# A change to a kernel

A Trainium2 kernel in raw Bass. Each change is traced through the code before it is run; then its result is given, and at the end why.

## The inputs

From the reference program:

~~~python
D_MODEL = 1024
BATCH = 1
SEQ = 1024
DEPTH = 2
DEC_BATCH = 8
DEC_SEQ = 1
PAST_LEN = 8192
PAGE_SIZE = 128
D_LRU = D_MODEL // 2
LRU_HEADS = 8
LRU_HD = D_LRU // LRU_HEADS
LRU_C = 8.0
CONV_W = 4
RET_HEADS = 4
RET_DK = D_MODEL // 16
RET_DV = 2 * RET_DK
D_RET = RET_HEADS * RET_DV
ROPE_BASE = 10000.0
SSD_HD = 64
D_SSD = D_MODEL // 2
SSD_HEADS = D_SSD // SSD_HD
SSD_GROUPS = 2
SSD_DSTATE = 128
SSD_CONV_DIM = D_SSD + 2 * SSD_GROUPS * SSD_DSTATE
D_MIX = D_LRU + D_RET + D_SSD
IN_SIZES = (D_LRU, D_LRU, RET_HEADS * RET_DK, RET_HEADS * RET_DK, D_RET, D_RET, D_SSD, SSD_CONV_DIM, SSD_HEADS)
D_IN = 2 * D_LRU + 2 * RET_HEADS * RET_DK + 2 * D_RET + D_SSD + SSD_CONV_DIM + SSD_HEADS
CHUNK = 128
D_FF = 128 * ((8 * D_MODEL // 3 + 127) // 128)
FFN_CONV_W = 3
EPS = 1e-6
kernel_name = 'hybrid_lru_retention_ssd_convffn_step'
~~~

The reference program's inputs, by name, type and shape:

~~~text
x_prompt: float32 [1, 1024, 1024]
x_sample: float32 [8, 1, 1024]
state_lru_conv: float32 [2, 8, 3, 512]
state_lru_h: float32 [2, 8, 512]
state_ret: float32 [2, 8, 4, 64, 128]
state_ssd_conv: float32 [2, 8, 3, 1024]
state_ssd: float32 [2, 8, 8, 64, 128]
state_ffn_conv: float32 [2, 8, 2, 2816]
norm_mix_g: float32 [2, 1024]
w_in: float32 [2, 1024, 4104]
lru_conv_w: float32 [2, 4, 512]
lru_conv_b: float32 [2, 512]
lru_wr: float32 [2, 8, 64, 64]
lru_br: float32 [2, 512]
lru_wi: float32 [2, 8, 64, 64]
lru_bi: float32 [2, 512]
lru_lambda: float32 [2, 512]
ret_norm_g: float32 [2, 4, 128]
ssd_conv_w: float32 [2, 4, 1024]
ssd_conv_b: float32 [2, 1024]
ssd_dt_bias: float32 [2, 8]
ssd_a_log: float32 [2, 8]
ssd_d: float32 [2, 8]
ssd_norm_g: float32 [2, 512]
w_out: float32 [2, 1536, 1024]
norm_ffn_g: float32 [2, 1024]
ffn_w_up: float32 [2, 1024, 5632]
ffn_conv_w: float32 [2, 3, 2816]
ffn_conv_b: float32 [2, 2816]
ffn_w_down: float32 [2, 2816, 1024]
norm_final_g: float32 [1024]
~~~

## The kernel

This version passes the check below. Parts that the changes do not touch are left out, as marked.

~~~python
from contextlib import ExitStack
import numpy as np
import concourse.bass as bass
from concourse import mybir
ALU = mybir.AluOpType
ACT = mybir.ActivationFunctionType
F32 = mybir.dt.float32
F32R = mybir.dt.float32r
AX_X = mybir.AxisListType.X
P = 128
D_MODEL, SEQ, DEPTH, DEC = 1024, 1024, 2, 8
PAST_LEN = 8192
T = SEQ + DEC
NG = 3
TG = T // NG
KD = D_MODEL // P
CHUNK = 128
NCH = SEQ // CHUNK
# ... lines 19 to 25 left out
EPS = 1e-6
# ... lines 27 to 32 left out
FIRST_ENTRIES, PER_BLOCK, LAST_ENTRIES = 8, 18, 22
# ... lines 34 to 91 left out
    for ms, points in zip(DURING, POINTS):
# ... lines 93 to 95 left out
        at, upto, done = {}, 0.0, 0.0
# ... lines 97 to 110 left out
        for point, _ in points:
# ... lines 112 to 119 left out
LOOPED = FB - 2
ENTRIES = FIRST_ENTRIES + PER_BLOCK * LOOPED + LAST_ENTRIES
PIECES = FIRST_ENTRIES + 22 * LOOPED + 26
DOWNS = KD * LOOPED + 12
# ... lines 124 to 129 left out
        self.nc, self.ctx, self.before = nc, ctx, before
        self.sems, self.count, self.at, self.delta = {}, {}, {}, {}
        self.loops, self.turns = [], {}
    def sem(self, kind):
        if kind not in self.sems:
            self.sems[kind] = self.ctx.enter_context(self.nc.semaphore(kind))
        return self.sems[kind]
    def on(self, kind, key=None, n=1):
        self.count[kind] = self.count.get(kind, 0) + n
        self.at[kind, key] = (self.count[kind], [x for x, _ in self.loops])
        return self.sem(kind), n
    def loop(self, name, turns, var):
        return _Loop(self, name, turns, var)
    def value(self, kind, key, last=False):
        src = self.before or self
        if (kind, key) not in src.at:
# ... lines 146 to 154 left out
    def after(self, kind, key=None):
        return self.sem(kind), self.value(kind, key)
class Line:
    def __init__(self, sg, kind):
        self.sg, self.kind, self.n = sg, kind, 0
    def step(self):
        self.n += 1
        return self.sg.on(self.kind, self.n)
    def last(self):
        return self.sg.after(self.kind, self.n)
def pick(tile, base, blk, stride, off, n=1):
    if isinstance(blk, int):
        at = base + blk * stride + off
# ... lines 168 to 185 left out
def build(nc, io, ctx, before):
    sg = Signals(nc, ctx, before)
    def sb(name, shape, dt=F32):
        return ctx.enter_context(nc.sbuf_tensor("sb_" + name, shape, dt))
    x = sb("x", [P, KD, T])
    w_raw = sb("w_raw", [P, 2, 1024])
    w_hi = sb("w_hi", [P, 2, 1024], F32R)
    w_lo = sb("w_lo", [P, 2, 1024], F32R)
# ... lines 194 to 197 left out
    rstd = sb("rstd", [P, T])
    raw = sb("raw", [P, 2, T + 3])
    par = sb("par", [P, NPAR])
    gains = sb("gains", [P, (2 * DEPTH + 1) * KD])
    ident = sb("ident", [P, P])[:]
    ones = sb("ones", [P, P])
    gf = sb("gf", [P, KD])
    small = sb("small", [P, 64])
    rt = sb("rt", [P, NCH + 1])
# ... lines 207 to 212 stand in the diff
        pt = mx("pt", [P, 6, T])
        h_hi = mx("h_hi", [P, KD, T], F32R)
        ch = mx("ch", [P, 3584])
        ev = mx("ev", [P, 2, T])
# ... lines 217 to 226 left out
    fpt = sb("fpt", [P, 2, T])
    rawx = sb("rawx", [P, 1024])
    wsum = sb("wsum", [P, 512])
    tab = sb("tab", [P, T])
    ps = ctx.enter_context(nc.psum_tensor("ps", [P, 8, 512], F32))
# ... lines 232 to 261 left out
    def g3(ap):
        return ap.rearrange("p (g n) -> p g n", g=NG)
# ... lines 264 to 268 left out
    M0 = 2
    LAST_IN = RING["in", INS[-1], NG - 1]
    def xt(u):
        return pt[:, 2:4, :] if u in (2, 4) else xt2[:]
    def values_ready(u):
        r = RING["in", TILE0[UNITS[u]] + 3, NG - 1]
        return sg.after(f"p_free{r % NB}", r)
    def Y(u):
        if u == 4:
            return h_hi[:, KD - 2:KD, :], h_lo[:, KD - 2:KD, :]
# ... lines 279 to 284 stand in the diff
        return ap.rearrange("p (g n) -> p g n", g=2)
    def pair_bank(b):
# ... lines 287 to 291 left out
    def w_place(t, e):
        r = e % 3
        return t[:, r // 2, 512 * (r % 2):512 * (r % 2) + 512]
# ... lines 295 to 300 left out
        sem, n = sg.sem(f"f_raw{f % 3}"), 16 * (f // 3 + 1)
# ... lines 302 to 308 left out
    def seen(kind, layer, b, n, ahead=0):
        per, first, step = STEPS[kind]
# ... lines 311 to 318 left out
    def d_freed(layer, b, n):
        if isinstance(b, int):
            return sg.sem("d_free"), layer * DOWNS + (b * KD + n + M0)
        return sg.sem("d_free"), layer * DOWNS + b * KD + (n + M0)
# ... lines 323 to 330 left out
    def h_cols(t, k, g):
        at = (I1 if k < 4 else I2) * 4 * H + (k % 4) * H
        if g == 0:
            return flat(t)[:, at:at + TG]
        if g == 2:
            return flat(t)[:, at + 4 * H + 2 * TG - H:at + 5 * H]
        step = 4 * H - TG
        return flat(t)[:, at + TG:at + TG + 2 * step].rearrange("p (a n) -> p a n", a=2)[:, :, 0:TG // 2]
    def h_row(t, k):
        i = I1 if k < 4 else I2
        return t[:, i:i + 2, k % 4, :]
    y2_hi = p_hi[:, I7].rearrange("p k n -> p (k n)").rearrange("p (j n) -> p j n", j=2)
# ... lines 343 to 351 stand in the diff
    block = ctx.enter_context(nc.Block())
    @block.sync
    def _(sp):
        def step():
            sp.sem_inc(sg.sem("sync_steps"), 1)
        sp.dma_start(w_raw[:, 0, :], io["w"][0]).then_inc(sg.sem("w_raw0"), 16)
        sp.dma_start(gains[:], io["gains"]).then_inc(*sg.on("gains_loaded", None, 16))
# ... lines 359 to 362 left out
        sp.dma_start(ident, io["con"][:, 0:P]).then_inc(*sg.on("ident_loaded", None, 16))
# ... lines 364 to 367 left out
        with sp.Fori(0, DEPTH) as layer, sg.loop("layer", DEPTH, layer):
# ... lines 369 to 374 left out
            def more(upto):
                while fill[0] < min(upto, MIXS):
                    weights(fill[0])
# ... lines 378 to 386 stand in the diff
                step()
                sp.dma_start(io["proj"][i], ev[:, EV[i], :]).then_inc(*sg.on(f"ev_stored{EV[i]}", i, 16))
# ... lines 389 to 614 left out
            sp.dma_start(w_raw[:, 1, :], io["w"][layer * SLOTS + (SLOTS + 1)]).then_inc(sg.sem("w_raw1"), 16)
            for j in range(2):
                sp.wait_ge(sg.sem(f"ffn_stored{j}"), layer * (16 * FB) + 16 * FB)
# ... lines 618 to 628 stand in the diff
        for kind in ("old_rows", "small_stored", "rows_stored", "ffn_stored0", "ffn_stored1", "y_stored0", "y_stored1"):
            sp.wait_ge(sg.sem(kind), (before or sg).count.get(kind, 16))
            step()
    @block.gpsimd
    def _(pool):
        pool.wait_ge(*sg.after("ones_ready"))
        pool.nop().then_inc(sg.sem("w_split_done"), FREE)
        def hi_of(o, a, cols):
            nc.gpsimd.tensor_tensor(o, a, ones[:, 0:1].to_broadcast([P, cols]), ALU.mult).then_inc(sg.sem("w_hi_done"), 1)
# ... lines 638 to 640 left out
        with pool.Fori(0, DEPTH) as layer, sg.loop("layer", DEPTH, layer):
            with pool.Fori(0, PAIRS - 1) as i, sg.loop("split", PAIRS - 1, i):
                for q in range(2):
# ... lines 644 to 647 left out
                    lo_of(w_lo[:, q, :], w_raw[:, q, :], w_hi[:, q, :]).then_inc(sg.sem("w_split_done"), 1)
            def lo(b, e, src):
                r = e if b is None else e + 2
                pool.wait_ge(*seen("f_hi", layer, b, e + 1))
                lo_of(w_place(w_lo, r), src, w_place(w_hi, r)).then_inc(sg.sem("f_lo"), 1)
            def los_done(b, e):
                pool.wait_ge(*seen("f_lo", layer, b, e))
            def sums_done(b, n):
# ... lines 656 to 693 left out
            def split_half(q, h, n):
# ... lines 695 to 697 left out
                return lo_of(w_lo[:, q, s], w_raw[:, q, s], w_hi[:, q, s])
# ... lines 699 to 701 left out
            pool.wait_ge(*seen("f_done", layer, LOOPED, turn(19)))
            split_half(0, 0, 2)
            pool.wait_ge(*seen("f_done", layer, LOOPED, turn(20)))
# ... lines 705 to 710 stand in the diff
        behind = []
        def weights_done():
            if behind:
                q, r = behind.pop()
                pe.wait_ge(*sg.after("p_ready", r))
                pe.nop().then_inc(sg.sem(f"w_used{q}"), 1)
        def three(o, wh, wl, ah, al, first, last):
            mm(o, wh, ah, start=first, stop=False)
            mm(o, wh, al, start=False, stop=False)
            return mm(o, wl, ah, start=False, stop=last)
# ... lines 721 to 724 left out
        def bank(r):
# ... lines 726 to 730 left out
        def in_piece(p):
            _, i, g = p
# ... lines 733 to 744 left out
        def out_piece(p):
            _, u, mo, g = p
# ... lines 747 to 753 left out
            yh, yl = Y(u)
# ... lines 755 to 761 left out
        def first_out_pieces(u, pieces):
# ... lines 763 to 766 left out
            yh, yl = Y(u)
# ... lines 768 to 782 left out
        def fin_piece(p):
            _, mo, g = p
# ... lines 785 to 789 left out
            for k in range(4):
                yh, yl = Y(4 + k // 2)
# ... lines 792 to 805 left out
        def token_sums(key, freed=None):
            for c in range(NCH + 1):
                s = slice(c * CHUNK, min((c + 1) * CHUNK, T))
                ins = mm(ps[0:s.stop - s.start, 7, c:c + 1], rstd[:, s], ones[:, 0:1], start=True, stop=True)
                if c == 0 and freed:
                    ins.then_inc(sg.sem(freed), 1)
            ins.then_inc(*sg.on("tok_sum", key))
# ... lines 813 to 873 left out
        def decode_s(u):
            for w in range(2):
                for h in range(4):
                    v = tok[0:8, w, 56 + 4 * u + h:57 + 4 * u + h].to_broadcast([8, 64])
                    c0, r0 = 256 + 16 * w + 8 * (h // 2), 64 * (h % 2)
# ... lines 879 to 929 left out
        def gates(u, j):
            pe.wait_ge(*sg.after("conv_done", (u, j)))
            for g in range(NG):
# ... lines 933 to 937 left out
                else:
                    pe.wait_ge(*sg.after("sig", (u - 1, 2 * NG + n - 2)))
# ... lines 940 to 947 left out
        for _ in range(20):
            mm(ps[:, 3, 0:128], ones[:], ones[:], start=True, stop=True)
        with pe.Fori(0, DEPTH) as layer, sg.loop("layer", DEPTH, layer):
            def tile_k(bank0, q, k, last):
                w = slice(k * P, (k + 1) * P)
                return three_wide(ps[:, bank0:bank0 + 3, :], w_hi[:, q, w], w_lo[:, q, w], h_hi[:, k, :], h_lo[:, k, :],
                                  k == 0, last)
            slot_ready(0)
            pe.wait_ge(sg.sem("d_free"), layer * DOWNS + (M0 - 1))
            for k in range(5):
                pe.wait_ge(sg.sem("h_split"), layer * KD + (k + 1))
                tile_k(4, 0, k, False)
            slot_ready(1)
# ... lines 961 to 979 stand in the diff
                for g, (c0, n) in enumerate(DT):
# ... lines 981 to 990 stand in the diff
            for c in range(NCH + 1):
                g, n = c // 3, min(CHUNK, T - c * CHUNK)
                q = slice(32 * g, 32 * g + 8)
                o = ps[0:n, 4 + g, 8 * (c % 3):8 * (c % 3) + 8]
                ins = mm(o, dtT[q, c % 3 * CHUNK:c % 3 * CHUNK + n], ident[q, 32 * g:32 * g + 8], start=True, stop=True)
# ... lines 996 to 998 left out
            for u in range(2):
                at = PLAN[u]
                if u == 1:
                    pe.wait_ge(*sg.after("da_ready"))
                    pe.wait_ge(*sg.after("sig", (0, 2 * NG - 1)))
                    mm(ps[:, 7, 128:192], C("causal", 0, 128), tok[:, 1, 0:64], start=True, stop=True)
                    mm(ps[:, 7, 192:256], ones[:], tok[:, 1, 0:64], start=True, stop=True).then_inc(*sg.on("cum_done"))
                run(at["pre"])
                if u == 1:
                    pe.wait_ge(*sg.after("cum_copied"))
                    mm(ps[0:64, 6, 0:128], tok[:, 2, 0:64], ident, start=True, stop=True).then_inc(*sg.on("cumT_done"))
# ... lines 1010 to 1034 left out
            def entry_ready(b, e):
                pe.wait_ge(*seen("f_lo", layer, b, e + 1))
            def product(b, bank0, e, panel):
                r = e + 2
                wh, wl = w_place(w_hi, r), w_place(w_lo, r)
# ... lines 1040 to 1046 left out
                ins.then_inc(sg.sem("f_done"), 1)
            def plain_tile(j):
# ... lines 1049 to 1051 left out
                for k in range(KD):
# ... lines 1053 to 1063 left out
                    if k % 4 == 3:
                        ins.then_inc(sg.sem("f_done"), 1)
                    if j == 1 and k == 3:
                        spread_rstd("ffn")
            def up_pair(b, pair):
# ... lines 1069 to 1073 left out
                else:
                    pe.wait_ge(*d_freed(layer, b, -1))
# ... lines 1076 to 1079 left out
                else:
                    pe.wait_ge(*seen("f_ev", layer, b, 0))
                    pe.wait_ge(*d_freed(layer, b, 0))
# ... lines 1083 to 1094 left out
            def down_piece(b, p, e, at, ys):
                if p < 2:
                    pe.wait_ge(*seen("f_ev", layer, b, 13 + p))
                else:
                    pe.wait_ge(*d_freed(layer, b, p - 1))
                wh, wl = w_place(w_hi, e + 2), w_place(w_lo, e + 2)
                n = 2 * len(ys)
                for k in range(n):
                    w = slice((at + k) * P, (at + k + 1) * P)
# ... lines 1104 to 1109 stand in the diff
                pe.wait_ge(*sg.after(f"p_free{b_}", last))
            token_sums("ffn")
            for j in range(1, 4):
                plain_tile(j)
            with pe.Fori(0, LOOPED) as b, sg.loop("ffn", LOOPED, b):
# ... lines 1115 to 1117 left out
                for p in range(KD):
                    if p % 2 == 0:
                        entry_ready(b, 14 + p // 2)
                    down_piece(b, p, 14 + p // 2, 2 * (p % 2), [Yf(False)])
# ... lines 1122 to 1124 left out
            for p in range(KD):
                if p == 4:
                    pe.wait_ge(*seen("f_split", layer, LOOPED, 2))
# ... lines 1128 to 1153 stand in the diff
        line = Line(sg, "act_line")
        def gain(m, g):
            return gains[:, g * KD + m:g * KD + m + 1] if isinstance(g, int) else gains[:, bass.ds(g * KD + m, 1)]
        def square(m, key):
            if m >= 2:
                act.wait_ge(*sg.after("sq_used", (key, m - 2)))
# ... lines 1160 to 1169 stand in the diff
            af(rt[:], rt[:], ACT.Sqrt).then_inc(*sg.on("tok_root", key))
        def root_table(u):
            af(small[:, 8 + u:9 + u], ones[:, 0:1], ACT.Sqrt)
        def y_free(u):
            if u == 4:
                act.wait_ge(*sg.after("p_ready", LAST_IN))
            elif u == 5:
                act.wait_ge(*sg.after("p_ready", RING["out", 3, KD - 1, NG - 1]))
            elif u > 0:
                act.wait_ge(*sg.after("p_ready", RING["out", u - 1, KD - 1, NG - 1]))
# ... lines 1180 to 1190 left out
        def tap_s(u, j):
# ... lines 1192 to 1196 left out
            af(tile, raw[:, j % 2, 3:T + 3], ACT.Identity, bias=A("ssd_b", t),
               scale=A("ssd_w", 4 * t + 3)).then_inc(*sg.on("tap", (u, j)))
        def tap_l(u, j):
            t = 2 * u + j
            act.wait_ge(*sg.after(f"raw_loaded{j}", (u, j)))
            af(pt[:, XC[u] + j, :], raw[:, j, 3:T + 3], ACT.Identity, bias=A("lru_b", t),
               scale=A("lru_w", 4 * t + 3)).then_inc(*sg.on("tap", (u, j)))
# ... lines 1204 to 1242 left out
        def widen_values(u):
            act.wait_ge(*sg.after("rope_done", u))
            act.wait_ge(*values_ready(u))
            for h in range(2):
                wide = raw[:, 1, 0:1024].rearrange("p (b h n) -> p b h n", b=DEC, h=2)[:, :, h, :]
# ... lines 1248 to 1257 left out
        def tail(u):
            act.wait_ge(*sg.after("sy_ready", u))
            if u < 4:
                act.wait_ge(*line.last())
                af(junk[0:8, :], ps[0:8, 6, 0:256], ACT.Square, accum_out=ss[0:8, 8:9]).then_inc(*sg.on("ss_done", u))
# ... lines 1263 to 1270 left out
            af(rr[:, 0:n], rr[:, 0:n], ACT.Sqrt).then_inc(*sg.on("rr_root", u))
# ... lines 1272 to 1275 left out
            yh, _ = Y(u)
# ... lines 1277 to 1282 left out
            for j in range(2):
                act.wait_ge(*sg.after("turned", (u, j)))
                af(yh[:, j, 0:SEQ].rearrange("p (a n) -> p a n", a=2), ps[:, 4 + 2 * j:6 + 2 * j, :], ACT.Identity,
                   scale=g[:, j:j + 1]).then_inc(*sg.on("y_hi", (u, j)))
# ... lines 1287 to 1295 left out
        af(rgc[:, 0, 0:1], ones[:, 0:1], ACT.Square)
        act.wait_ge(sg.sem("w_raw0"), 16)
        af(w_hi[:, 0, :], w_raw[:, 0, :], ACT.Identity).then_inc(*sg.on("first_hi", 0))
        act.wait_ge(*sg.after("gains_loaded"))
        for m in range(KD):
            if m == 5:
# ... lines 1302 to 1311 stand in the diff
            af(rgc[:, :, 1], rgc[:, :, 0], ACT.Exp, scale=-1.0).then_inc(*sg.on("lam_exp"))
# ... lines 1313 to 1323 stand in the diff
                q = slice(32 * g, 32 * g + 8)
                ins = af(dtT[q, 0:n], ps[q, 3, 0:n], ACT.Identity)
            ins.then_inc(*sg.on("dt_taken"))
            act.wait_ge(*sg.after("tok_spread", "mix"))
            af(rstd[:, 512:1024], ps[:, 3, :], ACT.Identity).then_inc(*sg.on("rstd_half"))
# ... lines 1329 to 1333 left out
            af(tok[:, 3, :], tok[:, 3, :], ACT.Exp, scale=-1.0).then_inc(*sg.on("dt_exp"))
            for u in range(2):
                if u == 1:
# ... lines 1337 to 1343 left out
                    af(tok[0:64, 3:5, 0:64], ps[0:64, 6, 0:128].rearrange("p (a n) -> p a n", a=2),
                       ACT.Identity).then_inc(*sg.on("cumT_ready"))
                    act.wait_ge(*sg.after("small_stored", (0, 1)))
                    act.wait_ge(*sg.after("y_split", 0))
                for j in range(2):
                    t = 2 * u + j
                    for g in range(NG):
# ... lines 1351 to 1354 left out
                        af(pt[:, 4 + j, gc(g)], ps[:, b0 + 1, 0:TG], ACT.Sigmoid,
                           bias=A("bi", t)).then_inc(*sg.on("sig", (u, n)))
# ... lines 1357 to 1359 left out
                act.wait_ge(*sg.after("sig", (u, 2 * NG - 1)))
                for j in range(2):
                    t = 2 * u + j
                    af((T0, T1)[j], pt[:, RG[u] + j, :], ACT.Tanh, scale=rgc[:, t, 3:4]).then_inc(*sg.on("tanh", (u, j)))
                    act.wait_ge(*sg.after("tanh", (u, j)))
                    af(pt[:, RG[u] + j, :], pt[:, RG[u] + j, :], ACT.Exp,
                       scale=rgc[:, t, 4:5]).then_inc(*sg.on("r_exp", (u, j)))
                    act.wait_ge(*sg.after("r_exp", (u, j)))
                    act.wait_ge(*sg.after("gated", (u, j)))
                    af(pt[:, XC[u] + j, :], pt[:, RG[u] + j, :], ACT.Square).then_inc(*sg.on("r_square", (u, j)))
# ... lines 1370 to 1428 left out
            def hi_row(m):
                af(h_row(p_hi, m), x[:, m, :].rearrange("p (a n) -> p a n", a=2), ACT.Identity,
                   scale=gf[:, m:m + 1]).then_inc(*sg.on("pn_hi", ("h", m)))
# ... lines 1432 to 1503 left out
            def tap(b, blk, tag, j):
                act.wait_ge(*seen("f_gate", layer, b, j + 1))
                wt = A_dyn(blk, j)
                af(fpt[:, j, :], raw[:, j, 2:T + 2], ACT.Identity, bias=wt[3],
                   scale=wt[2]).then_inc(*sg.on("ffn_tap", (tag, j)))
# ... lines 1509 to 1532 left out
            def next_block(b):
                for e in range(3):
                    hi(b, e, 1)
                act.wait_ge(*seen("f_done", layer, b, 0, 1))
# ... lines 1537 to 1554 left out
            act.wait_ge(*seen("f_done", layer, None, 1))
# ... lines 1556 to 1576 left out
            def next_tile(m):
                act.wait_ge(*d_freed(layer, LOOPED, 5 + m))
                refresh(m, layer * 2 + 2, "next")
            next_tile(0)
            hi(LOOPED, 19)
            next_tile(1)
            next_tile(2)
# ... lines 1584 to 1592 stand in the diff
        line = Line(sg, "dve_line")
        stt = v.scalar_tensor_tensor
        def add_square(m, key):
            dve.wait_ge(*sg.after("sq_tile", (key, m)))
            if m == 0:
                v.tensor_copy(rstd[:], ev[:, 0, :]).then_inc(*sg.on("sq_used", (key, 0)))
# ... lines 1599 to 1604 stand in the diff
        def part(m, g, key):
            dve.wait_ge(*sg.after("h_hi", (key, m)))
            gp = gains[:, bass.ds(g * KD + m, 1)] if not isinstance(g, int) else gains[:, g * KD + m:g * KD + m + 1]
            stt(h_lo[:, m, :], x[:, m, :], gp, h_hi[:, m, :].bitcast(F32),
                ALU.mult, ALU.subtract).then_inc(sg.sem("h_split"), 1)
        def token_norm(key, sums):
            dve.wait_ge(*sg.after("tok_sum", key))
            v.tensor_scalar(rt[:, 0:NCH], sums[:, 0:NCH], 1.0 / D_MODEL, EPS, ALU.mult, ALU.add)
            v.tensor_scalar(rt[0:DEC, NCH:NCH + 1], sums[0:DEC, NCH:NCH + 1], 1.0 / D_MODEL, EPS, ALU.mult,
                            ALU.add).then_inc(*sg.on("tok_ms", key))
            dve.wait_ge(*sg.after("tok_root", key))
            v.reciprocal(rt[:], rt[:]).then_inc(*sg.on("tok_rstd", key))
        def take_rstd():
            dve.wait_ge(*sg.after("tok_spread", "mix"))
            v.tensor_copy(rstd[:, 0:512], ps[:, 7, :])
            dve.wait_ge(*sg.after("rstd_half"))
            v.tensor_copy(rstd[:, SEQ:T], ps[:, 4, 400:408]).then_inc(*sg.on("rstd_ready", "mix"))
            dve.wait_ge(*sg.after("rstd_ready", "mix"))
        def evict(p):
# ... lines 1624 to 1626 left out
            if p[0] == "in":
                _, i, g = p
# ... lines 1629 to 1637 left out
                v.tensor_tensor(into, o, rstd[:, gc(g)], ALU.mult).then_inc(*sg.on(f"p_free{r % NB}", r))
            else:
                mo, g = p[-2:]
                v.tensor_tensor(x[:, mo, gc(g)], o, x[:, mo, gc(g)], ALU.add).then_inc(*sg.on(f"p_free{r % NB}", r))
# ... lines 1642 to 1671 left out
        def rope_cos(u, j):
# ... lines 1673 to 1679 left out
            stt(raw[:, j, 0:T], raw[:, j, 0:T], sc, T1, ALU.mult, ALU.mult)
        def rope_sin(u, j):
            sc = 1.0 if j == 0 else RET_DK ** -0.5
            stt(pt[:, j, :], pt[:, j, :], sc, T0, ALU.mult, ALU.mult).then_inc(*line.step())
        def rope_sum(u, j):
            dve.wait_ge(*line.last())
            ins = v.tensor_tensor(pt[:, j, :], pt[:, j, :], raw[:, j, 0:T], ALU.add)
# ... lines 1687 to 1694 stand in the diff
            rope_sum(u, j)
        def masked_queries(u):
            v.memset(qm, 0.0).then_inc(*line.step())
            dve.wait_ge(*line.last())
            for h in range(2):
                q = slice(64 * h, 64 * h + 64)
# ... lines 1701 to 1833 left out
        def tail(u):
# ... lines 1835 to 1844 left out
            v.tensor_scalar(rr[:, 0:n], ss[:, 0:n], 1.0 / w, EPS, ALU.mult, ALU.add).then_inc(*sg.on("rr_ms", u))
            dve.wait_ge(*sg.after("rr_root", u))
            v.reciprocal(rr[:, 0:n], rr[:, 0:n]).then_inc(*line.step())
# ... lines 1848 to 1852 left out
            for j in range(2):
# ... lines 1854 to 1858 left out
                v.tensor_tensor(o, o, ro.unsqueeze(2).to_broadcast([P, NCH, 128]), ALU.mult).then_inc(*sg.on("scaled", (u, j)))
# ... lines 1860 to 1864 left out
            yh, yl = Y(u)
# ... lines 1866 to 1884 left out
            if u == 4:
                pre = PLAN[5]["pre"]
                run(pre[:2])
                rope_sin(5, 1)
                run(pre[2:4])
# ... lines 1890 to 1895 stand in the diff
        v.nop().then_inc(sg.sem("d_free"), M0)
        v.nop().then_inc(sg.sem("par_free"), FREE)
        def first_lo(q):
# ... lines 1899 to 1902 left out
            v.tensor_tensor(w_lo[:, q, :], w_raw[:, q, :], w_hi[:, q, :].bitcast(F32),
                            ALU.subtract).then_inc(sg.sem("w_split_done"), 1)
        first_lo(0)
        dve.wait_ge(*sg.after("gains_loaded"))
        for m in range(KD):
# ... lines 1908 to 1921 stand in the diff
                                 gains[:, bass.ds(layer * (2 * KD), KD)].unsqueeze(2).to_broadcast([P, KD, SSD_H]),
                                 ALU.mult).then_inc(*sg.on("wdt_ready"))
            for kind, tiles in (("ssd", 8), ("lru", 4)):
                pv = A(kind + "_prev", 0, 24 * tiles).rearrange("p (t k b) -> p t k b", t=tiles, k=3)
                w = A(kind + "_w", 0, 4 * tiles).rearrange("p (t f) -> p t f", f=4)[:, :, 0:3]
                v.tensor_tensor(pv, pv, w.unsqueeze(3).to_broadcast([P, tiles, 3, DEC]), ALU.mult).then_inc(*line.step())
# ... lines 1928 to 1930 left out
            def log1p(e, s, s2, p):
                v.tensor_scalar(s, e, 2.0, None, ALU.add).then_inc(*line.step())
                dve.wait_ge(*line.last())
                v.reciprocal(s, s).then_inc(*line.step())
# ... lines 1935 to 1941 left out
                for n in (15, 13, 11, 9, 7, 5, 3):
                    stt(p, p, 1.0 / n, s2, ALU.add, ALU.mult).then_inc(*line.step())
                    dve.wait_ge(*line.last())
                stt(p, p, 1.0, s, ALU.add, ALU.mult).then_inc(*line.step())
# ... lines 1946 to 1954 left out
            v.tensor_scalar(rgc[:, :, 3], rgc[:, :, 2], 8.0, None, ALU.mult).then_inc(*line.step())
            dve.wait_ge(*line.last())
# ... lines 1957 to 1966 stand in the diff
            dve.wait_ge(*line.last())
            bias = A("dt_bias", 0, 8)
            for g in range(NG):
                n = 3 if g < 2 else 2
                o = tok[:, 2, 24 * g:24 * g + 8 * n].rearrange("p (c h) -> p c h", h=8)
                ins = v.tensor_tensor(o, ps[:, 4 + g, 0:8 * n].rearrange("p (c h) -> p c h", h=8),
                                      rt[:, 3 * g:3 * g + n].unsqueeze(2).to_broadcast([P, n, 8]), ALU.mult)
# ... lines 1974 to 1977 left out
            v.tensor_tensor(o, o, bias.unsqueeze(1).to_broadcast([P, 8, 8]), ALU.add).then_inc(*sg.on("dt_in"))
# ... lines 1979 to 1985 left out
            stt(tok[:, 1, :].rearrange("p (c h) -> p c h", h=8), tok[:, 0, :].rearrange("p (c h) -> p c h", h=8),
                     -1.0, small[:, 0:8].unsqueeze(1).to_broadcast([P, 9, 8]), ALU.mult, ALU.mult).then_inc(*sg.on("da_ready"))
# ... lines 1988 to 1990 left out
            for u in range(2):
# ... lines 1992 to 2010 left out
                for j in range(2):
                    dve.wait_ge(*sg.after("sig", (u, NG * j + NG - 1)))
# ... lines 2013 to 2098 left out
            def gp(m):
# ... lines 2100 to 2157 left out
            def piece_done(b, n, ahead=0):
                dve.wait_ge(*seen("f_done", layer, b, n, ahead))
# ... lines 2160 to 2244 left out
            def down(b, p, mo):
                piece_done(b, 15 + p)
                v.tensor_tensor(g3(x[:, mo, :]), down_bank(p)[:, :, 0:TG], g3(x[:, mo, :]),
                                ALU.add).then_inc(sg.sem("d_free"), 1)
# ... lines 2249 to 2251 left out
            v.tensor_copy(rstd[:, SEQ:T], ps[:, 4, 400:408]).then_inc(*sg.on("rstd_ready", "ffn"))
# ... lines 2253 to 2294 left out
            y_rest(LOOPED, 0, y2_hi, y2_lo, 0).then_inc(sg.sem("f_split"), 1)
            y_rest(LOOPED, 0, y2_hi, y2_lo, 1).then_inc(sg.sem("f_split"), 1)
            for p in range(2, 4):
# ... lines 2298 to 2332 stand in the diff
    log_g = np.log1p(-np.exp2(-5.0 - np.arange(RET_H, dtype=f8)))
    i = np.arange(CHUNK, dtype=f8)
# ... lines 2335 to 2448 left out
    d["gains"] = np.concatenate(g + [tiles(i["norm_final_g"])], axis=1)
# ... lines 2450 to 2478 left out
        at = np.argsort(order)
# ... lines 2480 to 2498 left out
    io = {k: nc.dram_tensor(k, a.shape, F32, kind="ExternalInput").ap() for k, a in arrays.items()}
    for k, shape in OUTS.items():
        io[k] = nc.dram_tensor(k, shape, F32, kind="ExternalOutput").ap()
# ... lines 2502 to 2509 left out
    before = program(bacc.Bacc("TRN2", target_bir_lowering=False, num_devices=1, dynamic_dma_scratch_size=1024), arrays, None)
# ... lines 2511 to 2514 left out
~~~

## The check

Each version is built for the chip and then run in the instruction-level simulator with its race detector on. The run must end, and the outputs must be finite and agree with the reference within bounds. A version can fail by a data race, a semaphore race, a deadlock, NaN or inf, wrong values, a read of memory that it has not written, or a refusal by the build. The simulator fills memory that was never written with NaN and refuses most reads of bytes that still belong to an earlier tile.

## Change 1, to the kernel above

~~~diff
--- before.py
+++ after.py
@@ -207,6 +207,7 @@
     ss = sb("ss", [P, 2 * NCH + 2])
     rr = sb("rr", [P, 2 * NCH + 2])
     rgc = sb("rgc", [P, 4, 6])
+    eps = sb("eps", [P, 2])
     with ExitStack() as mixer:
         def mx(name, shape, dt=F32):
             return mixer.enter_context(nc.sbuf_tensor("sb_" + name, shape, dt))
@@ -279,6 +280,13 @@
         return y_hi[:], y_lo[:]
     DT = [(0, 384), (384, 384), (768, T - 768)]
     dtT = ch[:, 3072:3456]
+    LAST_CHUNKS = [(0, 128, 256), (384, 512, 640), (768, 896, T - CHUNK)]
+    COPY_BANK = [3, 4, 3]
+    POOL_TILES = [(5, 6), (5, 6), (5,)]
+    def tg(g):
+        return slice(DT[g][0], DT[g][0] + DT[g][1])
+    def sums_ready(layer):
+        return sg.sem("sums_part"), layer * NG + NG
     n0, n1 = slice(0, H), slice(H, T)
     ta, tb = tab[:, n0], tab[:, n1]
     def g2(ap):
@@ -343,9 +351,9 @@
     y2_lo = p_lo[:, I7].rearrange("p k n -> p (k n)").rearrange("p (j n) -> p j n", j=2)
     P1_BANK, P5_BANK, P2_BANK, P6_BANK = (6, 4), (4, 6), 2, 0
     def out_tile(m):
-        return ev[:, m, :] if m < 2 else pt[:, m - 2, :]
-    def parts(m):
-        return [slice(0, 512), slice(512, T)] if m in (0, KD - 1) else [slice(0, T)]
+        return fpt[:, m - 5, :] if m in (5, 6) else raw[:, 0, 0:T] if m == 7 else pt[:, m, :]
+    def y_tiles(g):
+        return [m for m in range(KD) if m not in POOL_TILES[g]]
     fourths = [panel4[:, k, :] for k in range(4)]
     def Yf(last):
         return (y2_hi, y2_lo) if last else (y_hi[:], y_lo[:])
@@ -378,9 +386,9 @@
                     fill[0] += 1
             def spill(i):
                 if i == 24:
-                    sp.wait_ge(*sg.after("t0_scaled"))
+                    sp.wait_ge(*sg.after("tile_scaled", 0))
                 elif i == 25:
-                    sp.wait_ge(*sg.after("t1_scaled"))
+                    sp.wait_ge(*sg.after("tile_scaled", 1))
                 else:
                     last = RING["in", i, NG - 1]
                     sp.wait_ge(*sg.after(f"p_free{last % NB}", last))
@@ -618,11 +626,11 @@
                 step()
         for name in ("lru", "ssd", "ffn"):
             sp.dma_start(io[f"o_{name}_old"], io[f"i_{name}_old"]).then_inc(*sg.on("old_rows", None, 16))
-        for m in range(KD):
-            for n, s in enumerate(parts(m)):
-                sp.wait_ge(*sg.after("y_ready", (m, n)))
+        for g in range(NG):
+            for m in y_tiles(g):
+                sp.wait_ge(*sg.after("y_ready", (m, g)))
                 step()
-                sp.dma_start(io["y"][m][:, s], out_tile(m)[:, s]).then_inc(*sg.on(f"y_stored{m % 2}", (m, n), 16))
+                sp.dma_start(io["y"][m][:, tg(g)], out_tile(m)[:, tg(g)]).then_inc(*sg.on("y_stored0", (m, g), 16))
         for q in range(2):
             sp.wait_ge(sg.sem(f"w_raw{q}"), 16 * (DEPTH * PAIRS + 1))
             step()
@@ -705,6 +713,12 @@
             split_half(0, 1, 3).then_inc(sg.sem("w_split_done"), 1)
             pool.wait_ge(*seen("f_done", layer, LOOPED, turn(21)))
             split_half(1, 0, 4).then_inc(sg.sem("w_split_done"), 1)
+        for g in range(NG):
+            pool.wait_ge(*sg.after("rstd_half", ("last", g)))
+            for m in POOL_TILES[g]:
+                pool.wait_ge(*sg.after("rstd_half", ("y", m)))
+                nc.gpsimd.tensor_tensor(out_tile(m)[:, tg(g)], out_tile(m)[:, tg(g)], tab[:, tg(g)],
+                                        ALU.mult).then_inc(*sg.on("y_pool", (m, g)))
     @block.tensor
     def _(pe):
         mm = nc.tensor.matmul
@@ -961,19 +975,21 @@
             pe.wait_ge(sg.sem("d_free"), layer * DOWNS + M0)
             for k in range(5):
                 tile_k(0, 1, k, False)
+            pe.wait_ge(sg.sem("h_split"), layer * KD + 6)
+            tile_k(0, 1, 5, False)
             for k in range(5, KD):
                 pe.wait_ge(sg.sem("h_split"), layer * KD + (k + 1))
                 ins = tile_k(4, 0, k, k == KD - 1)
-            ins.then_inc(*sg.on("t0_ready"))
-            for k in range(5, KD):
+            ins.then_inc(*sg.on("tile_ready", 0))
+            for k in range(6, KD):
                 ins = tile_k(0, 1, k, k == KD - 1)
-                if k == 5:
+                if k == 6:
                     ins.then_inc(sg.sem("w_used0"), 1)
-            ins.then_inc(*sg.on("t1_ready"))
+            ins.then_inc(*sg.on("tile_ready", 1))
             pe.wait_ge(*sg.after("ident_loaded"))
             pe.wait_ge(*sg.after("const_loaded"))
             pe.wait_ge(*sg.after("ones_ready"))
-            pe.wait_ge(*sg.after("sums_done"))
+            pe.wait_ge(*sums_ready(layer))
             token_sums("mix", "w_used1")
             pe.wait_ge(*sg.after("wdt_ready"))
             for k in range(KD):
@@ -981,10 +997,10 @@
                     ins = mm(ps[32 * g:32 * g + 8, 3, 0:n], A("wdt", 8 * k, 8), x[:, k, c0:c0 + n],
                              start=k == 0, stop=k == KD - 1)
             ins.then_inc(*sg.on("dt_done"))
-            pe.wait_ge(*sg.after("t1_free"))
+            pe.wait_ge(*sg.after("tile_free", 1))
             run([("in", 26, 0)])
             pe.wait_ge(*sg.after("dt_taken"))
-            pe.wait_ge(*sg.after("t0_free"))
+            pe.wait_ge(*sg.after("tile_free", 0))
             spread_rstd("mix")
             run([("in", 26, 1)])
             pe.wait_ge(*sg.after("rstd_ready", "mix"))
@@ -1104,6 +1120,18 @@
                     yh, yl = ys[k // 2]
                     ins = three_wide(down_bank(p), wh[:, w], wl[:, w], yh[:, k % 2, :], yl[:, k % 2, :], k == 0, k == n - 1)
                 ins.then_inc(sg.sem("f_done"), 1)
+            def last_piece():
+                wh, wl = w_place(w_hi, 23), w_place(w_lo, 23)
+                for g in range(NG):
+                    for k in range(4):
+                        w = slice(k * P, (k + 1) * P)
+                        yh, yl = Yf(k >= 2)
+                        ins = three(ps[:, g, 0:DT[g][1]], wh[:, w], wl[:, w], yh[:, k % 2, tg(g)], yl[:, k % 2, tg(g)],
+                                    k == 0, k == 3)
+                    if g < NG - 1:
+                        ins.then_inc(*sg.on("last_part", g))
+                    else:
+                        ins.then_inc(sg.sem("f_done"), 1)
             plain_tile(0)
             for b_ in range(NB):
                 last = max(r for r in RING.values() if r % NB == b_)
@@ -1128,26 +1156,39 @@
                 if p % 2 == 0:
                     entry_ready(LOOPED, 14 + p // 2)
                 down_piece(LOOPED, p, 14 + p // 2, 2 * (p % 2), [Yf(p >= 4)])
-            for p in range(KD, 12):
+            for p in range(KD, 11):
                 entry_ready(LOOPED, 10 + p)
                 down_piece(LOOPED, p, 10 + p, 0, [Yf(False), Yf(True)])
-        pe.wait_ge(*sg.after("sq_used", ("next", KD - 2)))
-        token_sums("most")
-        pe.wait_ge(*sg.after("sq_tile", ("next", KD - 1)))
-        for c in range(NCH + 1):
-            s = slice(c * CHUNK, min((c + 1) * CHUNK, T))
-            ins = mm(ps[0:s.stop - s.start, 3, c:c + 1], ev[:, 1, s], ones[:, 0:1], start=True, stop=True)
-        ins.then_inc(*sg.on("tok_sum", "last"))
-        pe.wait_ge(sg.sem("d_free"), DEPTH * DOWNS + M0)
-        for _ in range(4):
-            mm(ps[:, 4, 0:128], ones[:], ones[:], start=True, stop=True)
-        pe.wait_ge(*sg.after("tok_rstd", "last"))
-        for c in range(NCH + 1):
-            n = min(CHUNK, T - c * CHUNK)
-            o = ps[:, c // 4, (c % 4) * CHUNK:(c % 4) * CHUNK + n]
-            ins = nc.tensor.transpose(o, rt[0:n, c:c + 1].to_broadcast([n, P]), ident[0:n, 0:n])
-            if c in (3, NCH):
-                ins.then_inc(*sg.on("spread", c // 4 - c // NCH))
+            entry_ready(LOOPED, 21)
+            pe.wait_ge(*d_freed(layer, LOOPED, 10))
+            last_piece()
+        def last_sums(g):
+            pe.wait_ge(*sg.after("sums_part", ("next", g)))
+            for n, c0 in enumerate(LAST_CHUNKS[g]):
+                ins = mm(ps[:, 5 + g, n:n + 1], rstd[:, c0:c0 + CHUNK], ones[:, 0:1], start=True, stop=True)
+            ins.then_inc(*sg.on("tok_sum", ("last", g)))
+        def spread_to(bank, g):
+            for n, c0 in enumerate(LAST_CHUNKS[g]):
+                at = c0 - DT[g][0]
+                ins = nc.tensor.transpose(ps[:, bank, at:at + CHUNK],
+                                          rt[:, NG * g + n:NG * g + n + 1].to_broadcast([P, P]), ident)
+            return ins
+        def last_spread(g):
+            pe.wait_ge(*sg.after("tok_rstd", ("last", g)))
+            spread_to(g, g).then_inc(*sg.on("spread", g))
+        def spread_again(g):
+            if g == 2:
+                pe.wait_ge(*sg.after("rstd_half", ("last", 0)))
+            spread_to(COPY_BANK[g], g).then_inc(*sg.on("spread", ("copy", g)))
+        last_sums(0)
+        last_sums(1)
+        last_spread(0)
+        last_sums(2)
+        spread_again(0)
+        last_spread(1)
+        spread_again(1)
+        last_spread(2)
+        spread_again(2)
     @block.scalar
     def _(act):
         af = nc.scalar.activation
@@ -1160,10 +1201,12 @@
             af(ev[:, m % 2, :], x[:, m, :], ACT.Square).then_inc(*sg.on("sq_tile", (key, m)))
         def part(m, g, key):
             af(h_hi[:, m, :], x[:, m, :], ACT.Identity, scale=gain(m, g)).then_inc(*sg.on("h_hi", (key, m)))
+        def last_square(g, key):
+            if g == 0:
+                act.wait_ge(*sg.after("sq_used", (key, KD - 3)))
+            af(ev[:, 1, tg(g)], x[:, KD - 1, tg(g)], ACT.Square).then_inc(*sg.on("sq_tile", (key, "last", g)))
         def refresh(m, g, key):
             square(m, key)
-            if m == KD - 2:
-                act.wait_ge(sg.sem("f_done"), layer * PIECES + PIECES)
             part(m, g, key)
         def root(key):
             act.wait_ge(*sg.after("tok_ms", key))
@@ -1302,10 +1345,15 @@
                 act.wait_ge(sg.sem("w_raw1"), 16)
                 af(w_hi[:, 1, :], w_raw[:, 1, :], ACT.Identity).then_inc(*sg.on("first_hi", 1))
             act.wait_ge(*sg.after(f"x_loaded{m}"))
-            part(m, 0, "start")
-        for m in range(KD):
+            if m < KD - 2:
+                part(m, 0, "start")
+        for m in range(KD - 1):
             square(m, "start")
+        for g in range(NG):
+            last_square(g, "start")
         with act.Fori(0, DEPTH) as layer, sg.loop("layer", DEPTH, layer):
+            for m in (KD - 2, KD - 1):
+                part(m, layer * 2, "top")
             act.wait_ge(*sg.after("par_loaded"))
             af(rgc[:, :, 0], A("lam", 0, 4), ACT.Abs).then_inc(*line.step())
             act.wait_ge(*line.last())
@@ -1313,11 +1361,11 @@
             af(small[:, 0:8], A("a_log", 0, 8), ACT.Exp).then_inc(*sg.on("a_exp"))
             af(gf[:], gains[:, bass.ds((layer * 2 + 1) * KD, KD)], ACT.Identity).then_inc(*sg.on("gf_ready"))
             act.wait_ge(sg.sem("h_split"), layer * KD + KD)
-            act.wait_ge(*sg.after("sums_done"))
-            act.wait_ge(*sg.after("t0_ready"))
-            af(g3(ev[:, 0, :]), ps[:, 4:7, 0:TG], ACT.Identity).then_inc(*sg.on("t0_free"))
-            act.wait_ge(*sg.after("t1_ready"))
-            af(g3(ev[:, 1, :]), ps[:, 0:3, 0:TG], ACT.Identity).then_inc(*sg.on("t1_free"))
+            act.wait_ge(*sums_ready(layer))
+            act.wait_ge(*sg.after("tile_ready", 0))
+            af(g3(ev[:, 0, :]), ps[:, 4:7, 0:TG], ACT.Identity).then_inc(*sg.on("tile_free", 0))
+            act.wait_ge(*sg.after("tile_ready", 1))
+            af(g3(ev[:, 1, :]), ps[:, 0:3, 0:TG], ACT.Identity).then_inc(*sg.on("tile_free", 1))
             root("mix")
             act.wait_ge(*sg.after("dt_done"))
             for g, (_, n) in enumerate(DT):
@@ -1584,9 +1632,35 @@
             hi(LOOPED, 20)
             next_tile(3)
             hi(LOOPED, 21)
-            for m in range(4, KD):
+            for m in (4, 5):
                 next_tile(m)
-        root("last")
+            act.wait_ge(*d_freed(layer, LOOPED, 5 + KD - 2))
+            square(KD - 2, "next")
+            af(eps[:, 1:2], ones[:, 0:1], ACT.Sqrt)
+            for g in range(NG):
+                act.wait_ge(*(sg.after("sq_used", ("x", g)) if g < NG - 1 else d_freed(layer, LOOPED, 5 + KD - 1)))
+                last_square(g, "next")
+        def copy_rstd(g):
+            act.wait_ge(*sg.after("spread", ("copy", g)))
+            af(tab[:, tg(g)], ps[:, COPY_BANK[g], 0:DT[g][1]], ACT.Identity).then_inc(*sg.on("rstd_half", ("last", g)))
+        def last_root(g):
+            act.wait_ge(*sg.after("tok_sum", ("last", g)))
+            af(rt[:, NG * g:NG * g + NG], ps[:, 5 + g, 0:NG], ACT.Sqrt, scale=1.0 / D_MODEL,
+               bias=eps[:, 0:1]).then_inc(*sg.on("tok_root", ("last", g)))
+        def store_pool(g):
+            for m in POOL_TILES[g]:
+                act.wait_ge(*sg.after("y_pool", (m, g)))
+                act.dma_start(io["y"][m][:, tg(g)], out_tile(m)[:, tg(g)]).then_inc(*sg.on("y_stored1", (m, g), 16))
+        for m in (5, 6):
+            af(out_tile(m), x[:, m, :], ACT.Identity, scale=gain(m, 2 * DEPTH)).then_inc(*sg.on("rstd_half", ("y", m)))
+        last_root(0)
+        last_root(1)
+        copy_rstd(0)
+        last_root(2)
+        copy_rstd(1)
+        copy_rstd(2)
+        for g in range(NG):
+            store_pool(g)
     @block.vector
     def _(dve):
         v = nc.vector
@@ -1599,6 +1673,11 @@
             else:
                 dve.wait_ge(*sg.after("sq_used", (key, m - 1)))
                 v.tensor_tensor(rstd[:], rstd[:], ev[:, m % 2, :], ALU.add).then_inc(*sg.on("sq_used", (key, m)))
+        def last_add(g, key):
+            dve.wait_ge(*sg.after("sq_tile", (key, "last", g)))
+            if g == 0:
+                dve.wait_ge(*sg.after("sq_used", (key, KD - 2)))
+            v.tensor_tensor(rstd[:, tg(g)], rstd[:, tg(g)], ev[:, 1, tg(g)], ALU.add).then_inc(*sg.on("sums_part", (key, g)))
         def refresh(m, g, key):
             add_square(m, key)
             part(m, g, key)
@@ -1687,8 +1766,6 @@
             if (u, j) in ((4, 1), (5, 0)):
                 ins.then_inc(*sg.on("rope_done", u))
                 dve.wait_ge(*sg.after("rope_done", u))
-            else:
-                ins.then_inc(*sg.on("rope_half", u))
         def rope(u, j):
             rope_cos(u, j)
             rope_sin(u, j)
@@ -1890,6 +1967,7 @@
                 rope_sum(5, 1)
         v.memset(rt[:], 1.0)
         v.memset(ss[:], 1.0)
+        v.memset(eps[:], EPS)
         v.memset(rr[:], 1.0).then_inc(*line.step())
         v.memset(ones[:], 1.0).then_inc(*sg.on("ones_ready"))
         dve.wait_ge(*line.last())
@@ -1908,14 +1986,15 @@
             if m == 5:
                 first_lo(1)
             dve.wait_ge(*sg.after(f"x_loaded{m}"))
-            part(m, 0, "start")
+            if m < KD - 2:
+                part(m, 0, "start")
         for m in range(KD - 1):
             add_square(m, "start")
+        for g in range(NG):
+            last_add(g, "start")
         with dve.Fori(0, DEPTH) as layer, sg.loop("layer", DEPTH, layer):
-            dve.wait_ge(sg.sem("sq_tile"), layer * KD + KD)
-            dve.wait_ge(sg.sem("sq_used"), layer * KD + (KD - 1))
-            v.tensor_tensor(rstd[:], rstd[:], ev[:, 1, :], ALU.add).then_inc(*sg.on("sums_done"))
-            v.nop().then_inc(*sg.on("sq_used", "mix"))
+            for m in (KD - 2, KD - 1):
+                part(m, layer * 2, "top")
             dve.wait_ge(*sg.after("par_loaded"))
             v.tensor_tensor(A("wdt", 0, 64).rearrange("p (k h) -> p k h", h=SSD_H),
                                  A("wdt", 0, 64).rearrange("p (k h) -> p k h", h=SSD_H),
@@ -1957,10 +2036,10 @@
             v.tensor_scalar(rgc[:, :, 4], rgc[:, :, 2], -8.0, None, ALU.mult).then_inc(*sg.on("lam_ready"))
             token_norm("mix", ps[:, 7, 0:NCH + 1])
             take_rstd()
-            dve.wait_ge(*sg.after("t0_free"))
-            v.tensor_tensor(ev[:, 0, :], ev[:, 0, :], rstd[:], ALU.mult).then_inc(*sg.on("t0_scaled"))
-            dve.wait_ge(*sg.after("t1_free"))
-            v.tensor_tensor(ev[:, 1, :], ev[:, 1, :], rstd[:], ALU.mult).then_inc(*sg.on("t1_scaled"))
+            dve.wait_ge(*sg.after("tile_free", 0))
+            v.tensor_tensor(ev[:, 0, :], ev[:, 0, :], rstd[:], ALU.mult).then_inc(*sg.on("tile_scaled", 0))
+            dve.wait_ge(*sg.after("tile_free", 1))
+            v.tensor_tensor(ev[:, 1, :], ev[:, 1, :], rstd[:], ALU.mult).then_inc(*sg.on("tile_scaled", 1))
             run(in_tile(26))
             dve.wait_ge(*sg.after("dt_turned"))
             v.memset(tok[:, 2, :], 0.0).then_inc(*line.step())
@@ -2298,35 +2377,42 @@
                 down(LOOPED, p, p)
             dve.wait_ge(*seen("f_split", layer, LOOPED, 2))
             v.nop().then_inc(*sg.on("par_free"))
-            for mo in range(KD):
+            for mo in range(KD - 1):
                 if mo < 4:
                     dve.wait_ge(*d_freed(layer, LOOPED, mo + 1))
-                if mo == KD - 1:
-                    add_square(mo - 1, "next")
                 down(LOOPED, 4 + mo, mo)
-                if mo == KD - 1:
-                    part(mo - 1, layer * 2 + 2, "next")
-                elif mo >= 1:
+                if mo >= 1:
                     refresh(mo - 1, layer * 2 + 2, "next")
-            part(KD - 1, layer * 2 + 2, "next")
-        dve.wait_ge(*sg.after("tok_sum", "most"))
-        v.tensor_scalar(rt[:, 0:NCH], ps[:, 7, 0:NCH], 1.0 / D_MODEL, EPS, ALU.mult, ALU.add)
-        v.tensor_scalar(rt[0:DEC, NCH:NCH + 1], ps[0:DEC, 7, NCH:NCH + 1], 1.0 / D_MODEL, EPS, ALU.mult,
-                        ALU.add).then_inc(*line.step())
-        dve.wait_ge(*line.last())
-        dve.wait_ge(*sg.after("tok_sum", "last"))
-        stt(rt[:, 0:NCH], ps[:, 3, 0:NCH], 1.0 / D_MODEL, rt[:, 0:NCH], ALU.mult, ALU.add)
-        stt(rt[0:DEC, NCH:NCH + 1], ps[0:DEC, 3, NCH:NCH + 1], 1.0 / D_MODEL, rt[0:DEC, NCH:NCH + 1], ALU.mult,
-            ALU.add).then_inc(*sg.on("tok_ms", "last"))
-        dve.wait_ge(*sg.after("tok_root", "last"))
-        v.reciprocal(rt[:], rt[:]).then_inc(*sg.on("tok_rstd", "last"))
-        wide = ps[:, 0:3, :].rearrange("p a n -> p (a n)")
-        for m in range(KD):
-            gp = gains[:, 2 * DEPTH * KD + m:2 * DEPTH * KD + m + 1]
-            for n, s in enumerate(parts(m)):
-                if m == 0:
-                    dve.wait_ge(*sg.after("spread", n))
-                stt(out_tile(m)[:, s], x[:, m, s], gp, wide[:, s], ALU.mult, ALU.mult).then_inc(*sg.on("y_ready", (m, n)))
+            add_square(KD - 2, "next")
+            for g in range(NG):
+                if g < NG - 1:
+                    dve.wait_ge(*sg.after("last_part", g))
+                else:
+                    piece_done(LOOPED, 15 + 11)
+                xg = x[:, KD - 1, tg(g)]
+                ins = v.tensor_tensor(xg, ps[:, g, 0:DT[g][1]], xg, ALU.add)
+                if g < NG - 1:
+                    ins.then_inc(*sg.on("sq_used", ("x", g)))
+                else:
+                    ins.then_inc(sg.sem("d_free"), 1)
+                last_add(g, "next")
+        def last_rstd(g):
+            dve.wait_ge(*sg.after("tok_root", ("last", g)))
+            v.reciprocal(rt[:, NG * g:NG * g + NG], rt[:, NG * g:NG * g + NG]).then_inc(*sg.on("tok_rstd", ("last", g)))
+        def scale_out(g, ms):
+            for m in ms:
+                gp = gains[:, 2 * DEPTH * KD + m:2 * DEPTH * KD + m + 1]
+                stt(out_tile(m)[:, tg(g)], x[:, m, tg(g)], gp, ps[:, g, 0:DT[g][1]], ALU.mult,
+                    ALU.mult).then_inc(*sg.on("y_ready", (m, g)))
+        last_rstd(0)
+        last_rstd(1)
+        dve.wait_ge(*sg.after("spread", 0))
+        scale_out(0, y_tiles(0)[:2])
+        last_rstd(2)
+        scale_out(0, y_tiles(0)[2:])
+        for g in (1, 2):
+            dve.wait_ge(*sg.after("spread", g))
+            scale_out(g, y_tiles(g))
     return sg
 def constants():
     f8 = np.float64
~~~

### Trace

1. Hunks in order.
- `eps [P,2]` is added in SBUF. Constants `LAST_CHUNKS`, `COPY_BANK`, `POOL_TILES`, `tg` and `sums_ready` are added. `out_tile` now maps to pt[:,0..4], fpt for tiles 5 and 6, and raw[:,0,0:T] for tile 7.
- sync: `tile_scaled` keys replace t0/t1, and y is stored per (tile, group) on `y_stored0`.
- gpsimd: a tail multiplies five pieces by `tab` (`y_pool`).
- tensor: tile_k is reordered, `tile_ready`/`tile_free` keys replace the old names, `last_piece` works by group, and the tail uses banks 0-7.
- scalar: `last_square` is added, parts 6 and 7 move to the layer top, the f_done wait goes, and a new tail issues DMAs.
- vector: `last_add`, the top parts, the grouped last down and a new tail are added. `rope_half` and the "mix" nop are removed.

2. Shapes. DT is (0,384), (384,384), (768,264). The last chunk list is 768, 896, 904, and 904+128 = 1032 = T. Columns 896-1023 are covered twice. Does the overlap spoil a value? In `spread_to`, chunk 904 goes to columns 136-263 and rewrites 136-255 with the same per-token value, and the matmuls complete in program order. rt columns run to 3*2+2 = 8, inside NCH+1 = 9. Each group fits one bank (384 fp32 of 512).

3. h_split counting. "start" gives 6 and the top of layer 0 gives 2, so 8. "next" gives 6 (refresh 0..5), so 14, and the next top gives 16. PE waits on `layer * KD + 6` and on k+1 up to 8, and then up to 16 in layer 1. These all match.

4. The removed wait `act.wait_ge(sg.sem("f_done"), layer * PIECES + PIECES)` guarded part(6)'s write to h_hi. Who guards it now? ACT passes `d_freed(layer, LOOPED, 5 + KD - 1)`, that is 12 downs plus M0 = 2, before the next layer's top. DVE's twelfth d_free follows `piece_done(LOOPED, 15 + 11)`, so every PE read of that layer is done. DVE's own top part follows the same wait. x tiles 6 and 7 are final by then.

5. d_free and banks. The wait before the 4:7 tile is layer*DOWNS+1 and before the 0:3 tile is layer*DOWNS+2; the last piece uses banks 0:3 and piece 10 uses 3:6. `last_piece` writes `ps[:, g, ...]` after d_freed(10), meaning downs 0..9 are freed, including piece 9 in 0:3. One f_done and one d_free per piece keep PIECES and DOWNS. DVE adds group g after `last_part` g, while PE is in another bank.

6. The square sum. `last_square(0)` overwrites ev[:,1] after sq_used(key,5), and tile 5 was the last user of ev[:,1]. `last_add(0)` waits for sq_used(key,6). ACT's group squares wait on ("x",g) or the twelfth d_free, so x is written first. sums_part is 3 before layer 0 and 6 before layer 1, which matches `layer * NG + NG`. The incrementing engine is DVE alone. sq_used becomes 7 at start and 9 a layer, but the printed waits go by key. Hidden users of "mix" or `rope_half` cannot be seen.

7. tile_* keys. Each kind is raised by one engine, 0 then 1, twice a layer. PE waits on tile_free 1 before banks 0:3 are reused. tile_k(0,1,5) now runs before bank group 4 finishes. The groups are in different banks, so no bits are cleared across them. `w_used0` rises at k==6, after the last read of slot 0.

8. Tail deadlock. PE: sums 0, sums 1, spread 0, sums 2, copy 0, spread 1, copy 1, spread 2, copy 2. ACT: out 5, out 6, root 0, root 1, copy 0, root 2, copy 1, copy 2. DVE: rstd 0, rstd 1, wait spread 0, two tiles, rstd 2, the rest. Copy 0 needs only tok_rstd 0 and sums 2. Root 2 follows copy 0, rstd 2 needs root 2, and spread 2 needs rstd 2. Copy 2 on PE needs ACT's copy 0. There is no cycle.

9. Tail PSUM. The Trainium skill's PSUM page makes any two engines on one bank and quadrant a collision. Sums sit in banks 5, 6 and 7. Bank 5 was last read by down 10 and bank 6 before it, earlier on DVE than sums_part 0. Spread g goes to bank g, which DVE read before tok_rstd 0. Copies use banks 3, 4, 3, and the second use of bank 3 waits on `rstd_half` ("last",0), raised by ACT's read. Everything lines up.

10. eps. `v.memset(eps[:], EPS)` precedes `ones_ready` on DVE. ACT writes only column 1 and reads column 0 as a [P,1] bias. The result is sqrt(sum/1024 + EPS), and DVE takes the reciprocal. The Sqrt bias and scale are legal. The added 8 bytes a partition are small; the total cannot be formed.

11. fpt. ACT writes both tiles whole after the twelfth d_free, so DVE's FFN work is over. Pool waits for ("y",m) and ("last",g), then multiplies in place in SBUF only. Is DVE's tile 6, group 2 write ordered after ACT's whole-tile write? Yes: ACT raises tok_root afterwards and DVE waits for it in `last_rstd`. ACT's DMAs wait on y_pool. The counts are 5*16 on y_stored1 and 19*16 on y_stored0, waited in full at the end.

12. raw[:,0,0:T] as tile 7 is new in the tail. The FFN reads it in `tap` and in DVE work that d_free orders. The `ffn_stored` DMAs are waited for on sync at the end of each layer. If they read raw, DVE's write would need an order with the last of them, and no printed DVE wait gives one. The DMA's source line is left out, so this stays open and is not counted as a fault.

13. pt[:,0..4] is a subset of what the tail used before. DVE writes it after spread 0, behind all of PE's last_piece reads and ACT's root 0.

14. Forecast: the printed counts, banks and waits close. The riskiest new access is DVE's write of raw[:,0], whose FFN compute readers close through `piece_done(LOOPED, 15 + 11)`. The store's source is the remaining doubt, and a data race would be the failure. A pass is the likelier outcome.

Verdict before the run: it passes the check (chance of passing: 62 in 100).

### Result

The version passed the check. It also gave the right result on a Trainium2 chip.

## Why change 1 passed

A near version failed with a data race:

~~~text
PsumBankConflict: PSUM bank conflict (core 0): Activation READ(ps) and the earlier DVE READ(ps) both use PSUM bank 0, partitions 0-31, and nothing orders them: the earlier instruction is DVE instruction #2489 and engine Activation is only synchronized with DVE instructions through #2486.
[cut]
~~~

From that version to this one:

~~~diff
--- before.py
+++ after.py
@@ -282,4 +282,5 @@
     dtT = ch[:, 3072:3456]
     LAST_CHUNKS = [(0, 128, 256), (384, 512, 640), (768, 896, T - CHUNK)]
+    COPY_BANK = [3, 4, 3]
     POOL_TILES = [(5, 6), (5, 6), (5,)]
     def tg(g):
@@ -1167,17 +1168,26 @@
                 ins = mm(ps[:, 5 + g, n:n + 1], rstd[:, c0:c0 + CHUNK], ones[:, 0:1], start=True, stop=True)
             ins.then_inc(*sg.on("tok_sum", ("last", g)))
+        def spread_to(bank, g):
+            for n, c0 in enumerate(LAST_CHUNKS[g]):
+                at = c0 - DT[g][0]
+                ins = nc.tensor.transpose(ps[:, bank, at:at + CHUNK],
+                                          rt[:, NG * g + n:NG * g + n + 1].to_broadcast([P, P]), ident)
+            return ins
         def last_spread(g):
             pe.wait_ge(*sg.after("tok_rstd", ("last", g)))
-            for n, c0 in enumerate(LAST_CHUNKS[g]):
-                at = c0 - DT[g][0]
-                ins = nc.tensor.transpose(ps[:, g, at:at + CHUNK], rt[:, NG * g + n:NG * g + n + 1].to_broadcast([P, P]),
-                                          ident)
-            ins.then_inc(*sg.on("spread", g))
+            spread_to(g, g).then_inc(*sg.on("spread", g))
+        def spread_again(g):
+            if g == 2:
+                pe.wait_ge(*sg.after("rstd_half", ("last", 0)))
+            spread_to(COPY_BANK[g], g).then_inc(*sg.on("spread", ("copy", g)))
         last_sums(0)
         last_sums(1)
         last_spread(0)
         last_sums(2)
+        spread_again(0)
         last_spread(1)
+        spread_again(1)
         last_spread(2)
+        spread_again(2)
     @block.scalar
     def _(act):
@@ -1632,6 +1642,6 @@
                 last_square(g, "next")
         def copy_rstd(g):
-            act.wait_ge(*sg.after("spread", g))
-            af(tab[:, tg(g)], ps[:, g, 0:DT[g][1]], ACT.Identity).then_inc(*sg.on("rstd_half", ("last", g)))
+            act.wait_ge(*sg.after("spread", ("copy", g)))
+            af(tab[:, tg(g)], ps[:, COPY_BANK[g], 0:DT[g][1]], ACT.Identity).then_inc(*sg.on("rstd_half", ("last", g)))
         def last_root(g):
             act.wait_ge(*sg.after("tok_sum", ("last", g)))
~~~

The near version breaks in the tail, where two engines need the same rstd row. DVE's `scale_out` reads `ps[:, g, 0:DT[g][1]]`, and ACT must copy that row into `tab` for Pool, which cannot read PSUM. The near version's `copy_rstd` waited on `spread`, g and read `ps[:, g, 0:DT[g][1]]`, the bank `scale_out` was reading. Both engines wait for the same PE transposes, and nothing orders the two reads. The message names Activation READ and DVE READ of `ps`, bank 0; the pair is likely `copy_rstd(0)` and a `scale_out(0, ...)` product.

The rule comes from the Trainium skill's PSUM page: two engines on one bank and quadrant at once collide, reads against reads included. The message applies it.

Here `spread_again` has PE write the row a second time, into `COPY_BANK = [3, 4, 3]`, and ACT reads the row only there, after its own `("copy", g)` signal. DVE keeps banks 0 to 2. Bank 3 is used twice, and `pe.wait_ge(*sg.after("rstd_half", ("last", 0)))` holds PE's second write until ACT's first read is done. The sums in banks 5 to 7 are read by ACT alone, in `last_root`.

The trace in hindsight. The forecast was right. Step 9 decided it: banks 0 to 2 for DVE, 3 and 4 for ACT, and the wait before bank 3 is reused. Step 2 is false in "Columns 896-1023 are covered twice": the chunks at 896 and 904 overlap in 904-1023, 120 columns, which agrees with that step's own 136-255. Step 5's "DVE adds group g after `last_part` g" holds for groups 0 and 1 only; group 2 waits in `piece_done(LOOPED, 15 + 11)`. Step 9's "Everything lines up" was not shown for the earlier readers of banks 3 and 4, and its "last read by down 10" rests on `down_bank`, whose body is left out. Step 12's doubt over the `ffn_stored` source is settled for the simulator, whose race detector found nothing; the hidden users in step 6 likewise. The chip run gave the right result.

To carry over. When a change lets a second engine read a PSUM result, check that the two readers are ordered or use different banks, since two reads collide as well. When the extra bank is used again, look for the wait that holds the writer until the earlier read is done.
